# A change to a kernel

A Trainium2 kernel in Tile for eight cores. Each change is traced through the code before it is run; then its result is given, and at the end why.

## The inputs

From the reference program:

~~~python
D_MODEL = 2048
BATCH = 1
SEQ = 256
DEPTH = 1
RET_QK_DIM = 128
RET_V_DIM = 256
RET_HEADS = D_MODEL // RET_V_DIM
RET_QK_WIDTH = RET_HEADS * RET_QK_DIM
RET_WIDTH = RET_HEADS * RET_V_DIM
CHUNK = 128
DIFF_HEAD_DIM = 128
DIFF_V_DIM = 2 * DIFF_HEAD_DIM
DIFF_HEADS = D_MODEL // DIFF_V_DIM
DIFF_QK_WIDTH = DIFF_HEADS * 2 * DIFF_HEAD_DIM
DIFF_WIDTH = DIFF_HEADS * DIFF_V_DIM
Q_BLOCK = 128
ROPE_THETA = 10000.0
NORM_EPS = 1e-6
SUBLN_EPS = 1e-5
SPLIT_SIZES = (RET_QK_WIDTH, RET_QK_WIDTH, RET_WIDTH, RET_WIDTH,
               DIFF_QK_WIDTH, DIFF_QK_WIDTH, DIFF_WIDTH, DIFF_WIDTH,
               D_MODEL, D_MODEL)
SPLIT_POINTS = tuple(int(v) for v in np.cumsum(SPLIT_SIZES)[:-1])
IN_WIDTH = int(sum(SPLIT_SIZES))
kernel_name = 'hybrid_retention_diffattn_gated_block'
_drawn_inputs = setup_float32
def setup_float32(seed: int = 0) -> dict:
    key = jax.random.key(0)
    ks = jax.random.split(key, 12)
    f32 = jnp.float32
    x = jax.random.normal(ks[0], (BATCH, SEQ, D_MODEL), f32)
    norm_w = 1.0 + 0.02 * jax.random.normal(ks[1], (DEPTH, D_MODEL), f32)
    w_in = jax.random.normal(ks[2], (DEPTH, D_MODEL, IN_WIDTH), f32) * D_MODEL ** -0.5
    w_ret_up = jax.random.normal(ks[3], (DEPTH, RET_WIDTH, D_MODEL), f32) * RET_WIDTH ** -0.5
    w_diff_up = jax.random.normal(ks[4], (DEPTH, DIFF_WIDTH, D_MODEL), f32) * DIFF_WIDTH ** -0.5
    w_out = jax.random.normal(ks[5], (DEPTH, D_MODEL, D_MODEL), f32) * D_MODEL ** -0.5
    lambda_q1 = 0.1 * jax.random.normal(ks[6], (DEPTH, DIFF_HEAD_DIM), f32)
    lambda_k1 = 0.1 * jax.random.normal(ks[7], (DEPTH, DIFF_HEAD_DIM), f32)
    lambda_q2 = 0.1 * jax.random.normal(ks[8], (DEPTH, DIFF_HEAD_DIM), f32)
    lambda_k2 = 0.1 * jax.random.normal(ks[9], (DEPTH, DIFF_HEAD_DIM), f32)
    subln_w = 1.0 + 0.02 * jax.random.normal(ks[10], (DEPTH, DIFF_V_DIM), f32)
    final_norm_w = 1.0 + 0.02 * jax.random.normal(ks[11], (D_MODEL,), f32)
    return {'x': x, 'norm_w': norm_w, 'w_in': w_in, 'w_ret_up': w_ret_up,
            'w_diff_up': w_diff_up, 'w_out': w_out, 'lambda_q1': lambda_q1,
            'lambda_k1': lambda_k1, 'lambda_q2': lambda_q2, 'lambda_k2': lambda_k2,
            'subln_w': subln_w, 'final_norm_w': final_norm_w}
def setup_float32(seed=0):
    import zlib
    import numpy as np
    out = dict(_drawn_inputs(seed))
    spreads = {}
    factors = {'norm_w': 3.48,
     'lambda_q1': 30.988,
     'lambda_q2': 4.15,
     'lambda_k2': 5.648,
     'subln_w': 22.432,
     'final_norm_w': 8.457,
     'lambda_k1': 2.671}
    for name, (base, spread) in spreads.items():
        noise = np.random.default_rng([zlib.crc32(name.encode()), seed]).standard_normal(out[name].shape)
        drawn = base * np.exp(spread * noise) if base else spread * noise
        out[name] = jnp.asarray(drawn.astype(out[name].dtype))
    for name, factor in factors.items():
        out[name] = (out[name] * factor).astype(out[name].dtype)
    return out
def setup_inputs():
    return {k: jnp.asarray(v).astype(jnp.bfloat16) for k, v in setup_float32(0).items()}
~~~

## The kernel

This version passes the check below.

~~~python
import contextlib
import math
import numpy as np
import concourse.bass as bass
import concourse.tile as tile
from concourse import masks, mybir
from concourse.replica_groups import get_cc_xor_peer_info
F32 = mybir.dt.float32
BF16 = mybir.dt.bfloat16
F16 = mybir.dt.float16
ALU = mybir.AluOpType
ACT = mybir.ActivationFunctionType
AX = mybir.AxisListType
D = 2048
S = 256
P = 128
KT = 16
R8 = ("core_a", "core_b", "hbm")
GROUPS = [list(range(8))]
def input_shard_spec():
    return {
        "w_ret_up": (None, None, R8),
        "w_diff_up": (None, None, R8),
        "w_out": (None, None, R8),
    }
def _tables():
    pos = np.arange(S, dtype=np.float64)
    ret_f = np.exp(-math.log(10000.0) * np.linspace(0.0, 1.0, 64))
    rope_f = 10000.0 ** (-np.arange(0, 128, 2) / 128.0)
    tabs = np.zeros((64, 4, S), np.float32)
    for i, f in enumerate((ret_f, rope_f)):
        ang = (pos[:, None] * f[None, :]).T
        tabs[:, 2 * i] = np.cos(ang)
        tabs[:, 2 * i + 1] = np.sin(ang)
    dec = np.zeros((8, P, 256), np.float32)
    k = np.arange(P)[:, None]
    j = np.arange(S)[None, :]
    for h in range(8):
        lg = np.log1p(-np.exp2(-5.0 - h))
        dec[h] = np.where(j >= k, np.exp(lg * np.maximum(j - k, 0)), 0.0)
    return tabs.astype(np.float16), dec.astype(np.float16)
def kernel(tc: tile.TileContext, ins: dict, outs: list) -> None:
    nc = tc.nc
    with (
        tc.tile_pool(name="cst", bufs=1) as cst,
        tc.tile_pool(name="wts", bufs=1) as wts,
        tc.tile_pool(name="act", bufs=1) as act,
        tc.tile_pool(name="ps", bufs=8, space=bass.MemoryType.PSUM) as psp,
        tc.manual_schedule(),
        contextlib.ExitStack() as es,
    ):
        _body(tc, nc, ins, outs, cst, wts, act, psp, es)
def _body(tc, nc, ins, outs, cst, wts, act, psp, es):
    V, A, G, T, SY = nc.vector, nc.scalar, nc.gpsimd, nc.tensor, nc.sync
    tabs_np, dec_np = _tables()
    tabs_d = nc.inline_tensor(tabs_np, name="rot_tabs")
    dec_d = nc.inline_tensor(dec_np, name="decay_tab")
    x = ins["x"].rearrange("o (t p) d -> p (o t) d", p=P)
    w_in = ins["w_in"].rearrange("o (k p) n -> p (o k) n", p=P)
    out = outs[0].rearrange("o (t p) d -> p (o t) d", p=P)
    def bank(name, shape, dt=F32):
        return psp.tile(shape, dt, name=name, tag="bank")
    def f2k(name, shape):
        return act.tile(shape, F32, name=name, tag="f2k", bufs=8)
    zero = cst.tile([P, 512], BF16, name="zero")
    V.memset(zero[:], 0.0)
    ident = cst.tile([P, P], BF16, name="ident")
    masks.make_identity(nc, ident[:])
    xchunks = [(0, 2), (2, 4)]
    xs = {}
    def loadx(i, eng):
        a, b = xchunks[i]
        t = act.tile([P, 2, (b - a) * P], BF16, name=f"x{i}")
        eng.dma_start(out=t[:], in_=x[:, :, a * P:b * P])
        for k in range(a, b):
            xs[k] = (t, k - a)
    wd, wq, wv = {}, {}, {}
    def view(off, n, stride):
        w = n * 8
        j0, dj = off // w, stride // w
        return w_in.rearrange("p k (j c) -> p k j c", c=w)[:, :, j0:j0 + dj + 1:dj, :]
    def dma2(eng, t, src):
        if t.shape[1] == 1 or len(t.shape) == 3:
            eng.dma_start(out=t[:], in_=src)
        else:
            for j in range(2):
                eng.dma_start(out=t[:, :, j, :], in_=src[:, :, j, :])
    def w1_parts(ks, pid, alloc=True):
        a, b = ks
        n = b - a
        h256 = bass.ds(pid * 256, 256)
        qa, qb = {0: (0, 2), 1: (0, 0)}.get(a, ks)
        d = q = v = None
        if alloc:
            d = wts.tile([P, n, 2, 256], BF16, name=f"wd{a}")
            if qb > qa:
                q = wts.tile([P, qb - qa, 256], BF16, name=f"wq{a}")
            v = wts.tile([P, n, 2, 256], BF16, name=f"wv{a}")
            for i in range(n):
                wd[a + i] = (d, i)
                wv[a + i] = (v, i)
            for i in range(qb - qa):
                wq[qa + i] = (q, i)
        return (
            (d, view(6144, 256, 2048)[:, a:b, :, h256]),
            (q, w_in[:, qa:qb, 0:2048][:, :, bass.ds((pid % 2) * 1024 + (pid // 2) * 256, 256)] if qb > qa else None),
            (v, view(2048, 256, 8192)[:, a:b, :, h256]),
        )
    pid_a = A.partition_id()
    pid_v = V.partition_id()
    loadx(0, SY)
    loadx(1, SY)
    nw_raw = cst.tile([KT, P], BF16, name="nw_raw")
    G.dma_start(out=nw_raw[:], in_=ins["norm_w"].rearrange("o (k p) -> (o k) p", p=P))
    pid = SY.partition_id()
    p0, p1 = w1_parts((0, 1), pid_a), w1_parts((1, 2), pid_a)
    q0, q1 = w1_parts((0, 1), pid, False), w1_parts((1, 2), pid, False)
    dma2(A, *p0[0])
    dma2(A, *p1[0])
    x_pair = act.tile([P, 2, 2 * P], BF16, name="x_pair")
    A.dma_start(out=x_pair[:], in_=x[:, :, 512:1024][:, :, bass.ds((pid_a % 2) * 256, 256)])
    dma2(A, *p0[1])
    dma2(SY, p0[2][0], q0[2][1])
    dma2(SY, p1[2][0], q1[2][1])
    c2, c4, c8, c12 = (w1_parts(ks, pid) for ks in ((2, 4), (4, 8), (8, 12), (12, 16)))
    a2 = w1_parts((2, 4), pid_a, False)
    dma2(A, c2[0][0], a2[0][1])
    warm = cst.tile([P, 1], F32, name="warm")
    A.activation(warm[:], zero[:, 0:1], ACT.Exp)
    tabs = cst.tile([64, 4, S], F16, name="tabs")
    for i in (1, 2):
        dma2(SY, *c2[i])
    x_own = act.tile([P, 2, P], BF16, name="x_own")
    SY.dma_start(out=x_own[:], in_=x[:, :, D // 2:][:, :, bass.ds(pid * 128, 128)])
    dma2(SY, *c4[0])
    dma2(SY, *c4[2])
    dma2(SY, *c4[1])
    dma2(SY, *c8[0])
    dma2(SY, *c8[1])
    dma2(SY, *c8[2])
    dma2(SY, *c12[1])
    SY.dma_start(out=tabs[:, 0:2, :], in_=tabs_d[:, 0:2, :])
    dma2(SY, *c12[0])
    SY.dma_start(out=tabs[:, 2:4, :], in_=tabs_d[:, 2:4, :])
    for a in (0, 2):
        dma2(SY, c12[2][0][:, a:a + 2], c12[2][1][:, a:a + 2])
    h256 = bass.ds(pid * 256, 256)
    wz, wg = {}, {}
    xres = cst.tile([P, 2, 256], BF16, name="xres")
    fw = cst.tile([P, 256], BF16, name="fw")
    lam_raw = cst.tile([6, P], BF16, name="lam_raw")
    dec = cst.tile([P, 384], F16, name="dec")
    def load_z(a, n):
        t = wts.tile([P, n, 2, 256], BF16, name=f"wz{a}")
        for i in range(n):
            wz[a + i] = (t, i)
        return t, view(4096, 256, 8192)[:, a:a + n, :, h256]
    dma2(SY, *load_z(0, 4))
    dma2(SY, *load_z(4, 4))
    SY.dma_start(out=dec[:, 0:256], in_=dec_d[bass.ds(pid, 1), :, :].rearrange("o p n -> p (o n)"))
    wu = {}
    def load_up(nm, eng, halves=(0, 8)):
        if nm not in wu:
            wu[nm] = wts.tile([P, KT, 256], BF16, name=nm)
        src = ins[nm].rearrange("o (k p) n -> p (o k) n", p=P)
        for a in halves:
            eng.dma_start(out=wu[nm][:, a:a + 8, :], in_=src[:, a:a + 8, :])
    cmask = cst.tile([P, P], BF16, name="cmask")
    masks.make_causal_mask(nc, cmask[:], mask_val=-1e30)
    ones = cst.tile([P, P], F32, name="ones")
    G.memset(ones[:], 1.0)
    onesb = cst.tile([P, P], BF16, name="onesb")
    G.memset(onesb[:], 1.0)
    mhalf = cst.tile([P, 2], F32, name="mhalf")
    G.memset(mhalf[:], -0.5)
    epsf = cst.tile([P, 1], F32, name="epsf")
    G.memset(epsf[:], 1e-6)
    def rsqrt_cols(name, ss, inv_n, eps):
        m = cst.tile([P, 2], F32, name=name + "_m")
        G.tensor_scalar(m[:], ss[:], inv_n, eps, ALU.mult, ALU.add)
        r = cst.tile([P, 2], F32, name=name)
        G.tensor_tensor(r[:], m[:], mhalf[:], ALU.pow)
        return r
    o_ret = act.tile([P, 8, 2, S], BF16, name="o_ret")
    o_diff = act.tile([P, 8, 2, S], BF16, name="o_diff")
    ms = [[act.tile([P, 8, P], BF16, name=f"m_{hf}{cb}") for cb in range(2)] for hf in range(2)]
    h_all = [act.tile([P, 8, 128], F32, name=f"h_{i}") for i in range(2)]
    ss_all = [act.tile([P, 8, n], F32, name=f"ss_{i}") for i, n in ((0, 2), (1, 3))]
    xg = act.tile([P, 8, P + 4], F32, name="xg")
    xq = act.tile([P, 2, 2, P], F32, name="xq")
    rg = act.tile([P, S], BF16, name="rg")
    shared = [t[:] for t in (xg, xq, rg, o_ret, o_diff, *ms[0], *ms[1], *h_all, *ss_all)]
    cc = es.enter_context(tc.collective(replica_groups=GROUPS, shared_outs=shared, sems=12))
    def gather(i, dst, src, pat, wait=()):
        cc.remote_dma_broadcast_einops(dst[:], src[:], remote_sem=cc.sems[i], repeat=pat)
        if wait is not None:
            got = wait or (dst,)
            cc.wait_inc(cc.sems[i], 16 * len(got), acquire=[t[:] for t in got])
    p_dq = bank("p_dq", [P, 2, S])
    p_dk = bank("p_dk", [P, 2, S])
    p_rqk = bank("p_rqk", [P, 2, S])
    p_v = [bank(f"p_v{rt}", [P, 512]) for rt in range(2)]
    for i in range(4):
        pb = (p_dq, p_dk, p_rqk)[i % 3]
        T.matmul(pb[:].rearrange("p a s -> p (a s)"), zero[:, 0:P], zero[:], start=True, stop=i < 1)
    nwp = bank("nwp", [P, KT], BF16)
    nw = cst.tile([P, KT], F32, name="nw")
    ident2 = cst.tile([P, P], BF16, name="ident2")
    V.tensor_scalar(ident2[:], ident[:], 2.0, None, ALU.mult)
    xT = {}
    pt = {}
    ssp = cst.tile([P, 2, 2], F32, name="ssp")
    def squares(c):
        a, b = xchunks[c]
        for rt in range(2):
            junk = act.tile([P, 512], BF16, name="junk", bufs=2)
            A.activation(junk[:, 0:(b - a) * P], xs[a][0][:, rt, :], ACT.Square, accum_out=ssp[:, rt, c:c + 1])
    def transposes(c):
        a, b = xchunks[c]
        p = bank(f"xt{c}", [P, b - a, S], BF16)
        xt = xs[a][0]
        for i in range(b - a):
            for rt in range(2):
                T.transpose(p[:, i, rt * P:(rt + 1) * P], xt[:, rt, i * P:(i + 1) * P], ident[:])
        if c == 0:
            T.transpose(nwp[:], nw_raw[:], ident[:KT, :KT])
            V.tensor_copy(nw[:], nwp[:])
        for i in range(b - a):
            kt = a + i
            t = act.tile([P, S], BF16, name=f"xT{kt}")
            V.tensor_scalar(t[:], p[:, i, :], nw[:, kt:kt + 1], None, ALU.mult)
            xT[kt] = t
        squares(c)
    xo = act.tile([P, P + 4], F32, name="xo")
    par = pid_v % 2
    def swap(dst, src, si, parity):
        for arm in tc.SwitchCoreId([mybir.EngineType.Pool]):
            peer = get_cc_xor_peer_info(arm.logical, 1, node_id_4=arm.node_id_4)
            at = arm.logical % 2 if parity else slice(None)
            cc.remote_dma(dst[:, at], src[:, at], remote_sem=cc.sems[si], pid=peer.peer_pid,
                          routing_id=peer.peer_routing_id, dma_engine_mask=peer.peer_dma_mask)
        cc.wait_inc(cc.sems[si], 16, acquire=[dst[:]])
    def pair_block():
        p = bank("p_pair", [P, 2, S], BF16)
        for i in range(2):
            for rt in range(2):
                T.transpose(p[:, i, rt * P:(rt + 1) * P], x_pair[:, rt, i * P:(i + 1) * P], ident[:])
        nwq = cst.tile([P, 2], F32, name="nwq")
        V.tensor_copy(nwq[:].unsqueeze(1), nw[:, 4:8].rearrange("p (h k) -> p h k", k=2)[:, bass.ds(par, 1), :])
        for i in range(2):
            V.tensor_scalar(xq[:, bass.ds(par, 1), i, :].bitcast(BF16), p[:, i:i + 1, :], nwq[:, i:i + 1], None, ALU.mult)
        swap(xq, xq, 11, True)
        for i in range(4):
            xT[4 + i] = xq[:, i // 2, i % 2, :].bitcast(BF16)
        for rt in range(2):
            junk = act.tile([P, 512], BF16, name="junk", bufs=2)
            A.activation(junk[:, 0:256], x_pair[:, rt, :], ACT.Square, scale=0.5, accum_out=xo[:, P + 2 + rt:P + 3 + rt])
    def own_block():
        p = bank("p_own", [P, S], BF16)
        for rt in range(2):
            T.transpose(p[:, rt * P:(rt + 1) * P], x_own[:, rt, :], ident[:])
        nwo = cst.tile([P, 1], F32, name="nwo")
        V.tensor_copy(nwo[:], nw[:, 8:][:, bass.ds(pid_v, 1)])
        for rt in range(2):
            junk = act.tile([P, 512], BF16, name="junk", bufs=2)
            A.activation(junk[:, 0:P], x_own[:, rt, :], ACT.Square,
                         accum_out=xo[:, P + rt:P + rt + 1])
        V.tensor_scalar(xo[:, 0:P].bitcast(BF16), p[:, 0:S], nwo[:], None, ALU.mult)
        gather(9, xg, xo, "R p c -> S p R c")
        for i in range(8):
            xT[8 + i] = xg[:, i, 0:P].bitcast(BF16)
    def pass_qk(pb, sel, kts):
        for j in range(2):
            for kt in kts:
                if sel is None:
                    q, i = wq[kt]
                    w = q[:, i, j * P:(j + 1) * P]
                else:
                    d, i = wd[kt]
                    w = d[:, i, sel, j * P:(j + 1) * P]
                T.matmul(pb[:, j, :], w, xT[kt][:], start=False, stop=kt == KT - 1 and j == 1)
    def pass_v(kts, between=None):
        for rt in range(2):
            if rt and between:
                between()
            for kt in kts:
                v, i = wv[kt]
                T.matmul(p_v[rt][:], xT[kt][:, rt * P:(rt + 1) * P], v[:, i, :, :].rearrange("p j c -> p (j c)"),
                         start=kt == 0, stop=kt == KT - 1)
    def pass1(a, b):
        pass_qk(p_dq, 0, range(a, b))
        pass_qk(p_dk, 1, range(a, b))
        pass_qk(p_rqk, None, range(a, b))
        pass_v(range(a, b))
    transposes(0)
    transposes(1)
    pass_qk(p_dq, 0, range(0, 2))
    pass_qk(p_dk, 1, range(0, 2))
    pair_block()
    pass_qk(p_rqk, None, range(0, 2))
    pass_v(range(0, 2))
    pass_qk(p_dq, 0, range(2, 4))
    pass_qk(p_dk, 1, range(2, 4))
    pass_qk(p_rqk, None, range(2, 4))
    pass_v(range(2, 4), own_block)
    pass_qk(p_dq, 0, range(4, 8))
    pass_qk(p_dk, 1, range(4, 8))
    pass_v(range(4, 8))
    pass_qk(p_rqk, None, range(4, 8))
    pass_qk(p_dq, 0, range(8, 12))
    for i, nl in enumerate(("lambda_q1", "lambda_k1", "lambda_q2", "lambda_k2")):
        A.dma_start(out=lam_raw[i:i + 1, :], in_=ins[nl][0:1, :])
    A.dma_start(out=lam_raw[4:6, :], in_=ins["subln_w"].rearrange("o (e p) -> (o e) p", p=P))
    pass_qk(p_dk, 1, range(8, 12))
    ss = cst.tile([P, 2], F32, name="ss")
    ssl = cst.tile([P, 2], F32, name="ssl")
    V.tensor_reduce(ssl[:], ssp[:], AX.X, ALU.add)
    V.tensor_reduce(ss[:], xg[:, :, P:P + 4].rearrange("p r (k t) -> p t r k", k=2), AX.XY, ALU.add)
    V.tensor_tensor(ss[:], ss[:], ssl[:], ALU.add)
    r = rsqrt_cols("r", ss, 1.0 / D, 1e-6)
    rhi = cst.tile([P, 2], BF16, name="rhi")
    V.tensor_copy(rhi[:], r[:])
    rlo = cst.tile([P, 2], F32, name="rlo")
    V.tensor_tensor(rlo[:], r[:], rhi[:], ALU.subtract)
    dgs = act.tile([P, 2, 2, P], BF16, name="dgs")
    for i, src in enumerate((r, rlo)):
        for rt in range(2):
            V.tensor_scalar(dgs[:, i, rt, :], ident[:], src[:, rt:rt + 1], None, ALU.mult)
    hr = cst.tile([P, 2], F32, name="hr")
    V.tensor_scalar(hr[:], r[:], 0.5, None, ALU.mult)
    pass_qk(p_rqk, None, range(8, 12))
    def row_bcast():
        rb_ps = bank("rb_ps", [P, S])
        for i in range(2):
            T.matmul(rb_ps[:], onesb[:], dgs[:, i, :, :].rearrange("p t c -> p (t c)"), start=i == 0, stop=i == 1)
        A.copy(rb[:], rb_ps[:])
        for i, E in ((0, V), (2, G)):
            for q in (0, 64):
                E.tensor_tensor(tabr[q:q + 64, i:i + 2, :], tabs[:, i:i + 2, :],
                                rb[0:64].unsqueeze(1).broadcast_to([64, 2, S]), ALU.mult)
    rb = cst.tile([P, S], F32, name="rb")
    tabr = cst.tile([P, 4, S], F32, name="tabr")
    lp = bank("lp", [P, 6], BF16)
    T.transpose(lp[:], lam_raw[:], ident[:6, :6])
    lt = cst.tile([P, 6], F32, name="lt")
    V.tensor_copy(lt[:], lp[:])
    lj = cst.tile([P, 2], F32, name="lj")
    V.tensor_tensor(lj[:], lt[:, 0:4:2], lt[:, 1:4:2], ALU.mult)
    pass_v(range(8, 12), row_bcast)
    pass_qk(p_rqk, None, range(12, 16))
    ls = bank("ls", [P, 2])
    T.matmul(ls[:], ones[:], lj[:], start=True, stop=True)
    le = cst.tile([P, 2], F32, name="le")
    A.activation(le[:], ls[:], ACT.Exp)
    nlam = cst.tile([P, 1], F32, name="nlam")
    pass_qk(p_dq, 0, range(12, 16))
    pass_qk(p_dk, 1, range(12, 16))
    pass_v(range(12, 14))
    pass_v(range(14, 16))
    def rotary(name, pb, ti, swap):
        cos = tabr[:, ti:ti + 1, :].broadcast_to([P, 2, S])
        sin = tabr[:, ti + 1:ti + 2, :].broadcast_to([P, 2, S])
        t1 = f2k(name + "_t1", [P, 2, S])
        t2 = f2k(name + "_t2", [P, 2, S])
        if swap:
            sw = f2k(name + "_sw", [P, 2, S])
            A.activation(sw[0:64], pb[64:128], ACT.Copy, scale=-1.0)
            A.activation(sw[64:128], pb[0:64], ACT.Copy)
        else:
            V.scalar_tensor_tensor(t2[0:64], pb[64:128], -1.0, sin[64:128], ALU.mult, ALU.mult)
            V.tensor_tensor(t2[64:128], pb[0:64], sin[0:64], ALU.mult)
        V.tensor_tensor(t1[:], pb[:], cos, ALU.mult)
        if swap:
            V.tensor_tensor(t2[:], sw[:], sin, ALU.mult)
        return t1, t2
    def rotated(name, ts, E):
        o = act.tile([P, 2, S], BF16, name=name)
        E.tensor_tensor(o[:], ts[0][:], ts[1][:], ALU.add)
        return o
    p_z = [bank(f"p_z{rt}", [P, 512]) for rt in range(2)]
    def zproj(n0, n1):
        for n in range(n0, n1):
            ha, m = divmod(n, KT)
            rt, i8 = divmod(m, 8)
            kt = ha * 8 + i8
            w, i = wz[kt]
            T.matmul(p_z[rt][:], xT[kt][:, rt * P:(rt + 1) * P], w[:, i, :, :].rearrange("p j c -> p (j c)"),
                     start=kt == 0, stop=kt == KT - 1)
    p_g = {}
    def gproj(n0, n1):
        for n in range(n0, n1):
            b, m = divmod(n, 2 * KT)
            cb, kt = divmod(m, KT)
            if n % (2 * KT) == 0:
                p_g[b] = bank(f"p_g{b}", [P, 2, S])
            w, i = wg[kt]
            T.matmul(p_g[b][:, cb, :], w[:, i, b, cb * P:(cb + 1) * P], xT[kt][:], start=kt == 0, stop=kt == KT - 1)
    if True:
        rt1, rt2 = rotary("rqk", p_rqk, 0, False)
        rsend = act.tile([P, S], BF16, name="rsend")
        rqk = act.tile([P, 2, S], BF16, name="rqk")
        own, other = bass.ds(par, 1), bass.ds(1 - par, 1)
        V.tensor_tensor(rsend[:].unsqueeze(1), rt1[:, other, :], rt2[:, other, :], ALU.add)
        swap(rg, rsend, 10, False)
        t, src = load_z(8, 8)
        V.memset(t[:, 0, 0, 0:1], 0.0)
        V.tensor_tensor(rqk[:, own, :], rt1[:, own, :], rt2[:, own, :], ALU.add)
        dma2(SY, t, src)
        vg = view(14336, 256, 2048)[:, :, :, h256]
        gt = [wts.tile([P, 8, 2, 256], BF16, name=f"wg{a}") for a in (0, 8)]
        for b in range(2):
            for n, t in enumerate(gt):
                SY.dma_start(out=t[:, :, b, :], in_=vg[:, n * 8:n * 8 + 8, b, :])
                for i in range(8):
                    wg[n * 8 + i] = (t, i)
        load_up("w_ret_up", SY)
        load_up("w_diff_up", SY, (0,))
        dq = rotated("dq", rotary("dq", p_dq, 2, True), G)
        G.tensor_copy(dec[:, 256:384], dec[:, 0:128])
        dk = rotated("dk", rotary("dk", p_dk, 2, True), V)
        vv = []
        for rt in range(2):
            t = act.tile([P, 512], BF16, name=f"v{rt}")
            A.activation(t[:], p_v[rt][:], ACT.Copy, scale=r[:, rt:rt + 1])
            vv.append(t)
        V.tensor_copy(rqk[:, other, :], rg[:].unsqueeze(1))
        zproj(0, 7)
        V.tensor_tensor(nlam[:], le[:, 1:2], le[:, 0:1], ALU.subtract)
        V.tensor_scalar(nlam[:], nlam[:], -0.2, None, ALU.add)
        scale = 128.0 ** -0.5
        sds = []
        for qb in range(2):
            n = 128 * (qb + 1)
            sd = bank(f"s_d{qb}", [P, 2, n])
            for c in range(2):
                T.matmul(sd[:, c, :], dq[:, c, qb * P:(qb + 1) * P], dk[:, c, 0:n], start=True, stop=True)
            sds.append(sd)
        s_ret = bank("s_ret", [P, 384])
        T.matmul(s_ret[:, 0:256], rqk[:, 1, 0:128], rqk[:, 0, :], start=True, stop=True)
        T.matmul(s_ret[:, 256:384], rqk[:, 1, 128:256], rqk[:, 0, 128:256], start=True, stop=True)
        attn = act.tile([P, 384], BF16, name="attn")
        soft = []
        for qb in range(2):
            sd = sds[qb]
            n = 128 * (qb + 1)
            V.tensor_tensor(sd[:, :, n - P:n], sd[:, :, n - P:n], cmask[:].unsqueeze(1).broadcast_to([P, 2, P]), ALU.add)
            mx = cst.tile([P, 2], F32, name=f"mx{qb}")
            V.tensor_reduce(mx[:], sd[:], AX.X, ALU.max)
            nb = cst.tile([P, 2], F32, name=f"nb{qb}")
            V.tensor_scalar(nb[:], mx[:], -scale, None, ALU.mult)
            pe = act.tile([P, 2, 128 * (qb + 1)], BF16, name=f"pe{qb}")
            sm = cst.tile([P, 2], F32, name=f"sm{qb}")
            for c in range(2):
                A.activation(pe[:, c, :], sd[:, c, :], ACT.Exp, bias=nb[:, c:c + 1], scale=scale,
                             accum_out=sm[:, c:c + 1])
            soft.append((pe, sm))
        pT_ret = act.tile([P, 384], BF16, name="pT_ret")
        V.scalar_tensor_tensor(pT_ret[:], s_ret[:], scale, dec[:], ALU.mult, ALU.mult)
        zproj(7, 18)
        for qb in range(2):
            n = 128 * (qb + 1)
            pe, sm = soft[qb]
            rc = cst.tile([P, 2], F32, name=f"rc{qb}")
            V.reciprocal(rc[:], sm[:])
            rl = cst.tile([P, 1], F32, name=f"rl{qb}")
            V.tensor_tensor(rl[:], rc[:, 1:2], nlam[:], ALU.mult)
            t1 = act.tile([P, n], F32, name=f"at{qb}")
            V.tensor_scalar(t1[:], pe[:, 1, :], rl[:], None, ALU.mult)
            a0 = 128 * qb
            V.scalar_tensor_tensor(attn[:, a0:a0 + n], pe[:, 0, :], rc[:, 0:1], t1[:], ALU.mult, ALU.add)
        def head_out(nm, pT, vcol):
            o_ps = bank(nm + "_o", [P, 2, 256])
            vs = [vv[rt][:, vcol:vcol + 256] for rt in range(2)]
            T.matmul(o_ps[:, 0, :], pT[:, 0:128], vs[0], start=True, stop=True)
            T.matmul(o_ps[:, 1, :], pT[:, 128:256], vs[0], start=True, stop=False)
            T.matmul(o_ps[:, 1, :], pT[:, 256:384], vs[1], start=False, stop=True)
            return o_ps
        def head_stat(nm, o_ps, eps, gain):
            so = cst.tile([P, 2], F32, name=nm + "_so")
            for qb in range(2):
                junk = act.tile([P, 256], BF16, name="junk2", bufs=2)
                A.activation(junk[:], o_ps[:, qb, :], ACT.Square, accum_out=so[:, qb:qb + 1])
            rs = rsqrt_cols(nm + "_rs", so, 1.0 / 256, eps)
            sc = cst.tile([P, 2], F32, name=nm + "_sc")
            return sc, rs, gain
        def head_scale(sc, rs, gain):
            V.scalar_tensor_tensor(sc[:], rs[:], gain, hr[:], ALU.mult, ALU.mult)
            return sc
        def head_gate(ogs, qb, o_ps, sc, zz):
            og = act.tile([P, 256], BF16, name="og", bufs=4)
            V.scalar_tensor_tensor(og[:], o_ps[:, qb, :], sc[:, qb:qb + 1], zz[qb], ALU.mult, ALU.mult)
            ogs.append(og)
        def head_send(nm, ogs, dst, si, wt=None):
            oT_ps = bank(nm + "_oT", [P, 2, S], BF16)
            for qb in range(2):
                for eb in range(2):
                    T.transpose(oT_ps[:, eb, qb * P:(qb + 1) * P], ogs[qb][:, eb * P:(eb + 1) * P], ident[:])
            oT = act.tile([P, 2, S], BF16, name=nm + "_oTs")
            if wt is None:
                A.copy(oT[:], oT_ps[:])
            else:
                for eb in range(2):
                    A.activation(oT[:, eb, :], oT_ps[:, eb, :], ACT.Copy, scale=wt[:, eb:eb + 1])
            gather(si, dst, oT, "R p e s -> S p R e s")
        o_r = head_out("hr", pT_ret, 0)
        sc_r = head_stat("hr", o_r, 1e-6, 1.0)
        zproj(18, 24)
        at_ps = bank("at_ps", [P, 384], BF16)
        for b in range(3):
            T.transpose(at_ps[:, b * P:(b + 1) * P], attn[:, b * P:(b + 1) * P], ident[:])
        pT_diff = act.tile([P, 384], BF16, name="pT_diff")
        A.copy(pT_diff[:], at_ps[:])
        zproj(24, 27)
        o_d = head_out("hd", pT_diff, 256)
        sc_d = head_stat("hd", o_d, 1e-5, 0.8)
        zproj(27, 32)
        zr, zd, og_r, og_d = [], [], [], []
        for rt in range(2):
            th = f2k("th", [P, 512])
            A.activation(th[:], p_z[rt][:], ACT.Tanh, scale=hr[:, rt:rt + 1])
            zz = act.tile([P, 512], BF16, name=f"zz{rt}")
            V.scalar_tensor_tensor(zz[:], th[:], 1.0, p_z[rt][:], ALU.add, ALU.mult)
            zr.append(zz[:, 0:256])
            zd.append(zz[:, 256:512])
            if rt == 0:
                sc_r = head_scale(*sc_r)
            head_gate(og_r, rt, o_r, sc_r, zr)
        sc_d = head_scale(*sc_d)
        for rt in range(2):
            head_gate(og_d, rt, o_d, sc_d, zd)
        gproj(0, 21)
        head_send("hr", og_r, o_ret, 0)
        gproj(21, 27)
        head_send("hd", og_d, o_diff, 1, lt[:, 4:6])
        G.memset(wu["w_diff_up"][:, 8, 0:1], 0.0)
        load_up("w_diff_up", SY, (8,))
        SY.dma_start(out=xres[:], in_=x[:, :, h256])
        SY.dma_start(out=fw[:], in_=ins["final_norm_w"][h256].unsqueeze(0).broadcast_to([P, 256]))
        load_up("w_out", SY)
        gproj(27, 32)
        tg = []
        def gate(b):
            gr = f2k(f"gr{b}", [P, 2, S])
            V.tensor_tensor(gr[:], p_g[b][:], rb[:].unsqueeze(1).broadcast_to([P, 2, S]), ALU.mult)
            t = act.tile([P, 2, S], F32, name=f"tg{b}")
            A.activation(t[:], gr[:], ACT.Tanh, scale=0.5)
            tg.append(t)
        gate(0)
        gproj(32, 64)
        gate(1)
        A.activation(warm[:], epsf[:], ACT.Sqrt)
        u_ret = bank("u_ret", [P, 2, S])
        u_d = [[bank(f"u_d{hf}{cb}", [P, P]) for cb in range(2)] for hf in range(2)]
        def up_ret(cb, rows):
            for kt in range(KT):
                T.matmul(u_ret[:, cb, rows], wu["w_ret_up"][:, kt, cb * P:(cb + 1) * P],
                         o_ret[:, kt // 2, kt % 2, rows], start=kt == 0, stop=kt == KT - 1)
        def up_diff(hf, cb):
            rows = slice(hf * P, (hf + 1) * P)
            for kt in range(KT):
                T.matmul(u_d[hf][cb][:], wu["w_diff_up"][:, kt, cb * P:(cb + 1) * P],
                         o_diff[:, kt // 2, kt % 2, rows], start=kt == 0, stop=kt == KT - 1)
        m1 = f2k("m1", [P, 2, S])
        def mix_ret(cbs, rows):
            V.scalar_tensor_tensor(m1[:, cbs, rows], tg[0][:, cbs, rows], 1.0, u_ret[:, cbs, rows], ALU.add, ALU.mult)
        def mix(hf, cb):
            rows = slice(hf * P, (hf + 1) * P)
            m2 = act.tile([P, P], F32, name=f"m2{hf}{cb}")
            V.scalar_tensor_tensor(m2[:], tg[1][:, cb, rows], 1.0, u_d[hf][cb][:], ALU.add, ALU.mult)
            mx = act.tile([P, P], BF16, name=f"mix{hf}{cb}")
            V.tensor_tensor(mx[:], m2[:], m1[:, cb, rows], ALU.add)
            gather(MSEM[hf][cb], ms[hf][cb], mx, "R p s -> S p R s", () if hf else ms[hf] if cb else None)
        MSEM = [[2, 2], [3, 4]]
        r0, r1, full = slice(0, P), slice(P, S), slice(0, S)
        up_ret(0, full)
        up_ret(1, r0)
        mix_ret(slice(0, 2), r0)
        for cb in range(2):
            up_diff(0, cb)
            mix(0, cb)
        up_ret(1, r1)
        mix_ret(slice(0, 2), r1)
        for cb in range(2):
            up_diff(1, cb)
            mix(1, cb)
        hps = {}
        def residual(hf, i):
            c0, n = pieces[hf][i]
            hps[hf, c0] = bank(f"hp{hf}{c0}", [P, n])
            if on_pe(hf, i):
                T.matmul(hps[hf, c0][:], ident2[:], xres[:, hf, c0:c0 + n], start=True, stop=False)
        pieces = [[(0, 128), (128, 128)], [(0, 128), (128, 64), (192, 64)]]
        hq = [cst.tile([P, len(p)], F32, name=f"hq{i}") for i, p in enumerate(pieces)]
        on_pe = lambda hf, i: hf == 1
        ssem = [5, 6]
        dsem = [7, 8]
        def out_part(hf, i, between=None):
            c0, n = pieces[hf][i]
            hp = hps[hf, c0]
            cols = slice(c0, c0 + n)
            for k in range(KT):
                kt, w = 2 * (k % 8) + k // 8, ms[hf][k // 8][:, k % 8, :]
                T.matmul(hp[:], w, wu["w_out"][:, kt, cols], start=k == 0 and not on_pe(hf, i), stop=k == KT - 1)
            hs = act.tile([P, n // 2], F32, name=f"hs{hf}{c0}")
            junk = act.tile([P, 256], BF16, name="junk3", bufs=2)
            last = i == len(pieces[hf]) - 1
            hv, half = hp, 0.5
            if not on_pe(hf, i):
                hv, half = act.tile([P, n], F32, name=f"hv{hf}{c0}"), 1.0
                V.scalar_tensor_tensor(hv[:], hp[:], 0.5, xres[:, hf, cols], ALU.mult, ALU.add)
            def square():
                A.activation(junk[:, 0:n], hv[:], ACT.Square, scale=half, accum_out=hq[hf][:, i:i + 1])
                if last:
                    send(ssem[hf], ss_all[hf][:], hq[hf][:])
            if last:
                square()
                if between:
                    between()
            V.scalar_tensor_tensor(hs[:].bitcast(BF16), hv[:], half, fw[:, cols], ALU.mult, ALU.mult)
            send(dsem[hf], h_all[hf][:, :, c0 // 2:(c0 + n) // 2], hs[:], False)
            if last:
                cc.wait_inc(cc.sems[dsem[hf]], 16 * (i + 1), acquire=[h_all[hf][:]])
            if not last:
                square()
                if between:
                    between()
        def send(si, dst, src, wait=True):
            cc.remote_dma_broadcast_einops(dst, src, remote_sem=cc.sems[si], repeat="R p c -> S p R c")
            if wait:
                cc.wait_inc(cc.sems[si], 16, acquire=[dst])
        def rms_a(nm, sums):
            fs = cst.tile([P, 1], F32, name="fs" + nm)
            V.tensor_reduce(fs[:], sums, AX.XY, ALU.add)
            fm = cst.tile([P, 1], F32, name="fm" + nm)
            A.activation(fm[:], fs[:], ACT.Sqrt, scale=1.0 / D, bias=epsf[:])
            return fs, fm
        def rms_b(nm, fm):
            fr = cst.tile([P, 1], F32, name="fr" + nm)
            V.reciprocal(fr[:], fm[:])
            return fr
        def scale_piece(hf, fr, a, b, eng):
            hv = h_all[hf][:, a:b, :].bitcast(BF16)
            dst = out[:, hf, :].rearrange("p (r c) -> p r c", c=256)[:, a:b, :]
            V.tensor_scalar(hv, hv, fr[:], None, ALU.mult)
            eng.dma_start(out=dst, in_=hv)
        st = {}
        def stat0():
            st["fm"] = rms_a("0", ss_all[0][:])[1]
        def scale0():
            st["fr"] = rms_b("0", st["fm"])
            scale_piece(0, st["fr"], 0, 3, SY)
        for hf in range(2):
            for i in range(len(pieces[hf])):
                residual(hf, i)
        out_part(0, 0)
        out_part(0, 1)
        out_part(1, 0, stat0)
        out_part(1, 1)
        out_part(1, 2, scale0)
        scale_piece(0, st["fr"], 3, 8, SY)
        fs1, fm1 = rms_a("1", ss_all[1][:])
        fr1 = rms_b("1", fm1)
        scale_piece(1, fr1, 0, 2, SY)
        scale_piece(1, fr1, 2, 4, A)
        scale_piece(1, fr1, 4, 6, SY)
        scale_piece(1, fr1, 6, 8, A)
~~~

## The check

Each version is built for the chip and then run in the instruction-level simulator with its race detector on. The run must end, and the outputs must be finite and agree with the reference within bounds. A version can fail by a data race, a semaphore race, a deadlock, NaN or inf, wrong values, a read of memory that it has not written, or a refusal by the build. The simulator fills memory that was never written with NaN and refuses most reads of bytes that still belong to an earlier tile. Tile gives a tile its slot at its first write; tiles of one tag take their slots in the order in which the code first writes them, while other ready work may be reordered; a deadlock over slots is found when the kernel is built.

## Change 1, to the kernel above

~~~diff
--- before.py
+++ after.py
@@ -185,7 +185,7 @@
     o_diff = act.tile([P, 8, 2, S], BF16, name="o_diff")
     ms = [[act.tile([P, 8, P], BF16, name=f"m_{hf}{cb}") for cb in range(2)] for hf in range(2)]
     h_all = [act.tile([P, 8, 128], F32, name=f"h_{i}") for i in range(2)]
-    ss_all = [act.tile([P, 8, n], F32, name=f"ss_{i}") for i, n in ((0, 2), (1, 3))]
+    ss_all = [act.tile([P, 8, n], F32, name=f"ss_{i}") for i, n in ((0, 3), (1, 3))]
     xg = act.tile([P, 8, P + 4], F32, name="xg")
     xq = act.tile([P, 2, 2, P], F32, name="xq")
     rg = act.tile([P, S], BF16, name="rg")
@@ -589,8 +589,8 @@
             hps[hf, c0] = bank(f"hp{hf}{c0}", [P, n])
             if on_pe(hf, i):
                 T.matmul(hps[hf, c0][:], ident2[:], xres[:, hf, c0:c0 + n], start=True, stop=False)
-        pieces = [[(0, 128), (128, 128)], [(0, 128), (128, 64), (192, 64)]]
-        hq = [cst.tile([P, len(p)], F32, name=f"hq{i}") for i, p in enumerate(pieces)]
+        pieces = [[(0, 128), (128, 64), (192, 64)], [(0, 128), (128, 64), (192, 64)]]
+        hq = [cst.tile([P, n], F32, name=f"hq{i}") for i, n in enumerate((3, 3))]
         on_pe = lambda hf, i: hf == 1
         ssem = [5, 6]
         dsem = [7, 8]
@@ -654,6 +654,7 @@
                 residual(hf, i)
         out_part(0, 0)
         out_part(0, 1)
+        out_part(0, 2)
         out_part(1, 0, stat0)
         out_part(1, 1)
         out_part(1, 2, scale0)
~~~

### Trace

1. Hunks in order.
 - Hunk 1: `ss_all[0]` grows from [128,8,2] to [128,8,3] F32; it is a member of `shared`.
 - Hunk 2: `pieces[0]` becomes (0,128), (128,64), (192,64). `hq` is built from `(3, 3)`, so `hq0` is [128,3]. This touches tag `bank`, the `hv0*`, `hs0*` and `junk3` tiles, and semaphores 5 and 7.
 - Hunk 3: `out_part(0, 2)` is inserted after `out_part(0, 1)`.

2. Columns. `send` copies `hq[hf]` with "R p c -> S p R c". For half 0 the source is [128,3] and the destination [128,8,3], so c = 3 on both sides. Does every column of `hq0` have a writer? `square()` writes `hq[0][:, i:i+1]` for i = 0, 1, 2, and the send sits under `last`, with i = 2. All three columns are written before the source is read. `stat0` then reduces 24 sums per partition, all landed under the acquire.

3. Who is last? `last = i == len(pieces[hf]) - 1` gives i == 2. Part (0,1) therefore now runs its `square()` after its send, with no wait. Part (0,2) squares, sends the statistics, sends its data and waits. Without the new call the statistics would never leave; hunk 3 makes it.

4. Semaphore 7. The data sends of parts 0, 1 and 2 each use `dsem[0]`, which is `cc.sems[7]`. The single wait is `16 * (i + 1)` with i = 2, so 48 for three sends at 16 each. Could it be met early? Only these three sends use index 7, and 48 is their full sum; a mixture of partial increments below 48 cannot satisfy it. Semaphore 5 still receives one statistics send and a wait of 16. `MSEM` holds 2, 3 and 4, and half 1 uses 6 and 8, so nothing is shared.

5. Destination ranges in `h_all[0]` ([128,8,128] F32), `c0 // 2:(c0 + n) // 2`: 0:64, 64:96, 96:128. They are disjoint and cover 128 words. The sources `hs0*` hold 64, 32 and 32 words; bitcast to BF16 they are 128, 64 and 64 columns, matching `fw[:, cols]`. In-place scaling of the landed data is issued only after the wait of 48 with its acquire, in `scale0` and later.

6. PSUM slots. Does a sixth `hp` tile block the eight banks? In `residual`, half 0 issues no matmul, because `on_pe` is `hf == 1`; the three `hp1*` tiles get their first writes there, the `hp0*` tiles later in `out_part`. The first writes run `u_ret`, `u_d00`, `u_d01`, `u_d10`, `u_d11`, `hp10`, `hp1128`, `hp1192`, then `hp00`, `hp0128`, `hp0192`. The first eight fill eight banks; the last three need three of the five `u` banks back. Their final readers are `mix_ret` and `mix`, all earlier on the Vector queue and dependent on no `hp` tile. The three can be granted while `hp1*` stay live: six held, two spare. No cycle forms.

7. Accumulation in the new bank. For half 0, `start=k == 0 and not on_pe(hf, i)` is true at k = 0; k = 15 stops. The Trainium skill's PSUM page says the first matmul clears the bits of its bank and quadrants. `hp0192` has a bank of its own, so that clear cannot damage another open group. Output width 64 fits in 512 columns.

8. Operands. `hv0192` is [128,64] F32, written by Vector from one PSUM input and `xres` in SBUF, columns 192:256. The skill allows at most one PSUM tensor input, which holds. ScalarE's square reads `hv` with scale 1.0 and Vector multiplies by `half` = 1.0, so the value is 0.5*hp + x as for the other parts. `xres` has 256 columns, so nothing runs out of bounds.

9. Names and space. `hp0192`, `hs0192` and `hv0192` are new and distinct. Splitting leaves the `hs` and `hv` payload bytes equal; `ss_0` adds 32 bytes and `hq0` adds 4. Growth is tiny.

10. Neighbours. The extra part adds matmuls after (0,1) and before (1,0) on TensorE, in the same order on every core. Its sends precede its waits, and each peer issues them without needing half 1's output. A cross-core cycle was the question; none appears.

11. Forecast: the riskiest access is the three-part fill of `h_all[0]`, closed by `16 * (i + 1)` = 48; next is the sixth `hp` bank, closed by the early `u` releases. No fault was found, so a pass is expected.

Verdict before the run: it passes the check (chance of passing: 92 in 100).

### Result

The version passed the check.

## Why change 1 passed

A near version read memory that it had not written, or went out of bounds:

~~~text
concourse.bass_interp.WorkerFailure: Worker process crashed during simulation: 4 (exit code 1)
Worker 4 raised RuntimeError: Attempt to read data for sbuf tensor ss_0_212 (id: 51) accessed memory that's uninitialized
~~~

From that version to this one:

~~~diff
--- before.py
+++ after.py
@@ -186,5 +186,5 @@
     ms = [[act.tile([P, 8, P], BF16, name=f"m_{hf}{cb}") for cb in range(2)] for hf in range(2)]
     h_all = [act.tile([P, 8, 128], F32, name=f"h_{i}") for i in range(2)]
-    ss_all = [act.tile([P, 8, n], F32, name=f"ss_{i}") for i, n in ((0, 4), (1, 3))]
+    ss_all = [act.tile([P, 8, n], F32, name=f"ss_{i}") for i, n in ((0, 3), (1, 3))]
     xg = act.tile([P, 8, P + 4], F32, name="xg")
     xq = act.tile([P, 2, 2, P], F32, name="xq")
@@ -591,6 +591,5 @@
                 T.matmul(hps[hf, c0][:], ident2[:], xres[:, hf, c0:c0 + n], start=True, stop=False)
         pieces = [[(0, 128), (128, 64), (192, 64)], [(0, 128), (128, 64), (192, 64)]]
-        hq = [cst.tile([P, n], F32, name=f"hq{i}") for i, n in enumerate((4, 3))]
-        G.memset(hq[0][:], 0.0)
+        hq = [cst.tile([P, n], F32, name=f"hq{i}") for i, n in enumerate((3, 3))]
         on_pe = lambda hf, i: hf == 1
         ssem = [5, 6]
@@ -656,4 +655,5 @@
         out_part(0, 0)
         out_part(0, 1)
+        out_part(0, 2)
         out_part(1, 0, stat0)
         out_part(1, 1)
~~~

The place most easily broken is the completeness of half 0. With `pieces[0]` of three parts, `last = i == len(pieces[hf]) - 1` is true only at i = 2. The only `send(ssem[hf], ss_all[hf][:], hq[hf][:])` stands under `if last:` in `square()`, and the declaration `cc.wait_inc(cc.sems[dsem[hf]], 16 * (i + 1), ...)` stands under another `if last:` in `out_part`, after the data send. The line `out_part(0, 2)` alone makes both happen for half 0.

The near version has the same three pieces but lacks that call. No core sends its half 0 sums, nothing writes `ss_all[0]`, and no wait is declared for it. `stat0` still runs `rms_a("0", ss_all[0][:])`, whose `V.tensor_reduce` is the reader. The message names `ss_0_212` as uninitialized, which is that buffer. The missing columns of `hp0192` and the undeclared wait on `h_all[0]` were not reached in that run.

Here the three data sends give 16 each, 48 in all, equal to `16 * (i + 1)`, and their ranges 0:64, 64:96 and 96:128 fill `h_all[0]`. The wait declares the count, and later accesses of the acquired buffers are held by it. The deciding rule, that memory must be written before it is read, comes from the message; the missing writer follows from the code.

On a chip. No chip run of this version is shown, and a pass in the simulator leaves that open.

The trace in hindsight. The forecast was right. Step 3 decided it: it found that `last` needs i == 2 and that without the new call "the statistics would never leave", which is exactly how the near version failed. Step 2 (24 sums), step 4 (3 sends, 48), step 5 (64, 32 and 32 words) and step 9 (32 and 4 bytes) recount correctly. One sentence of step 10, "Its sends precede its waits", is not the order of the code: in part (0,2) `send` declares the wait of 16 for the statistics before the data send is issued. This does no harm, because `cc.wait_inc` as called here only declares a count for `ss_all[0]` and itself holds no engine, and the data send does not touch `ss_all[0]`, so the data send is not held back; "waits" in step 3 likewise means that a wait is declared. The other steps hold. The pass settles, for the simulator, the doubts about the sixth `hp` tile in step 6 and about cross-core order in step 10; no step rested on a left-out line.

To carry over. When a list of pieces grows and the final piece triggers a send and its declared wait, check that the unrolled calls reach the new last index, because otherwise the receiving buffer has no writer.
